# A change to a kernel

A Trainium2 kernel in Tile. Each change is traced through the code before it is run; then its result is given, and at the end why.

## The inputs

From the reference program:

~~~python
D_MODEL = 2048
BATCH = 1
SEQ = 256
DEPTH = 2
CHUNK = 64
N_META = 16
Q_BLOCK = 128
N_MIXERS = 2
RMS_EPS = 1e-6
DA_HEADS = 8
DA_HEAD_DIM = D_MODEL // (2 * DA_HEADS)
DA_V_DIM = 2 * DA_HEAD_DIM
ROPE_THETA = 500000.0
ROPE_DIM = DA_HEAD_DIM // 4
POOL_WINDOWS = (2, 4, 8, 16)
POOL_GROUPS = len(POOL_WINDOWS)
POOL_GROUP_DIM = D_MODEL // POOL_GROUPS
N_ATTN_LAYERS = (DEPTH + 1) // 2
N_POOL_LAYERS = DEPTH // 2
kernel_name = "hybrid_diffattn_pool_streaming_trunk"
_drawn_inputs = setup_inputs
def setup_inputs(seed: int = 0) -> dict:
    key = jax.random.key(seed)
    ks = jax.random.split(key, 16)
    D = D_MODEL
    f = jnp.float32
    nrm = jax.random.normal
    return {
        "x": nrm(ks[0], (BATCH, SEQ, D), f),
        "meta_tokens": nrm(ks[1], (N_META, D), f),
        "pre_norm_g": 1.0 + 0.05 * nrm(ks[2], (DEPTH, D), f),
        "post_norm_g": 1.0 + 0.05 * nrm(ks[3], (DEPTH, D), f),
        "attn_w_in": nrm(ks[4], (N_ATTN_LAYERS, D, 4 * D), f) * D ** -0.5,
        "attn_w_out": nrm(ks[5], (N_ATTN_LAYERS, D, D), f) * D ** -0.5,
        "attn_lambda_q1": 0.1 * nrm(ks[6], (N_ATTN_LAYERS, DA_HEAD_DIM), f),
        "attn_lambda_k1": 0.1 * nrm(ks[7], (N_ATTN_LAYERS, DA_HEAD_DIM), f),
        "attn_lambda_q2": 0.1 * nrm(ks[8], (N_ATTN_LAYERS, DA_HEAD_DIM), f),
        "attn_lambda_k2": 0.1 * nrm(ks[9], (N_ATTN_LAYERS, DA_HEAD_DIM), f),
        "attn_subln_g": 1.0 + 0.05 * nrm(ks[10], (N_ATTN_LAYERS, DA_V_DIM), f),
        "pool_w_in": nrm(ks[11], (N_POOL_LAYERS, D, 2 * D), f) * D ** -0.5,
        "pool_w_group": nrm(ks[12], (N_POOL_LAYERS, POOL_GROUPS, POOL_GROUP_DIM, POOL_GROUP_DIM), f) * POOL_GROUP_DIM ** -0.5,
        "pool_scale": 1.0 + 0.1 * nrm(ks[13], (N_POOL_LAYERS, D), f),
        "pool_w_out": nrm(ks[14], (N_POOL_LAYERS, D, D), f) * D ** -0.5,
    }
def setup_inputs(seed=0):
    import zlib
    import numpy as np
    out = dict(_drawn_inputs(seed))
    spreads = {}
    factors = {}
    for name, (base, spread) in spreads.items():
        noise = np.random.default_rng([zlib.crc32(name.encode()), seed]).standard_normal(out[name].shape)
        drawn = base * np.exp(spread * noise) if base else spread * noise
        out[name] = __import__('jax').numpy.asarray(drawn.astype(out[name].dtype))
    for name, factor in factors.items():
        out[name] = (out[name] * factor).astype(out[name].dtype)
    return out
~~~

## The kernel

This version passes the check below.

~~~python
import math
from contextlib import ExitStack
import numpy as np
import concourse.bass as bass
import concourse.tile as tile
from concourse import mybir
from concourse._compat import with_exitstack
F32 = mybir.dt.float32
F32R = mybir.dt.float32r
AF = mybir.ActivationFunctionType
ALU = mybir.AluOpType
AX = mybir.AxisListType
P = 128
D = 2048
KT = D // P
SEQ = 256
NMETA = 16
L = SEQ + NMETA
CHUNK = 64
NH = 8
DH = 128
ROPE = 32
THETA = 500000.0
EPS = 1e-6
WINDOWS = (2, 4, 8, 16)
LAM_INIT = 0.8 - 0.6 * math.exp(-0.3 * 0)
SCALE = DH ** -0.5
MASKED = -3.0e38
FIRST = (0, 1, 16, 17)
CW = 2048
TOK = ((0, 16), (16, 144), (144, 272))
WIN = (0, 16, 144)
C_PRE0, C_PRE1, C_POST0, C_SCALE, C_SUB, C_LAM, C_END = 0, 16, 32, 48, 64, 66, 70
@with_exitstack
def trunk(ctx: ExitStack, tc: tile.TileContext, first, hT, xt, gpost1, rope, w_in, w_out, p_in, p_grp, p_out, out):
    nc = tc.nc
    dve, act, pool, pe = nc.vector, nc.scalar, nc.gpsimd, nc.tensor
    const = ctx.enter_context(tc.tile_pool(name="const", bufs=1))
    wpool = ctx.enter_context(tc.tile_pool(name="wpool", bufs=3))
    base = ctx.enter_context(tc.tile_pool(name="base", bufs=1))
    psum = ctx.enter_context(tc.tile_pool(name="psum", bufs=8, space=bass.MemoryType.PSUM))
    def bank(name):
        return psum.tile([P, 512], F32, tag="bank", name=name)
    chunks = []
    for h in range(NH):
        for t in (2 * h, 2 * h + 1, 16 + 2 * h, 17 + 2 * h, 32 + 2 * h, 33 + 2 * h):
            chunks.append(w_in[t])
    chunks += [w_in[48 + t] for t in range(KT)]
    chunks += [w_out[t] for t in range(KT)]
    order1 = []
    for t in range(KT):
        order1.append(("u", t))
        if t in (8, 11, 14):
            order1.append(("m", (8, 11, 14).index(t)))
    order1 += [("g", 0), ("g", 1), ("m", 3)] + [("g", t) for t in range(2, KT)]
    for kind, t in order1:
        chunks.append(p_in[t] if kind == "u" else p_in[16 + t] if kind == "g" else p_grp[t])
    chunks += [p_out[t] for t in range(KT)]
    NCH = len(chunks)
    raw, halves, rest = {}, {}, {}
    def load(i, parts=1):
        if i >= NCH or i in raw:
            return
        t = wpool.tile([P, CW], F32, tag="raw", name=f"raw{i}", bufs=2)
        w = CW // parts
        for q in range(parts):
            nc.sync.dma_start(t[:, q * w:(q + 1) * w], chunks[i][:, q * w:(q + 1) * w])
        raw[i] = t
    def split(i, parts=1, dst=None):
        if i >= NCH or i in halves:
            return
        load(i, parts)
        if dst is None:
            hi = wpool.tile([P, CW], F32R, tag="hi", name=f"hi{i}")
            lw = wpool.tile([P, CW], F32R, tag="lo", name=f"lo{i}")
        else:
            hi, lw = dst
        w = CW // parts
        for q in range(parts):
            s = slice(q * w, (q + 1) * w)
            act.copy(hi[:, s], raw[i][:, s])
            rest[i] = dve.tensor_tensor(out=lw[:, s], in0=raw[i][:, s], in1=hi.bitcast(F32)[:, s], op=ALU.subtract)
        halves[i] = (hi, lw)
    cur = [0]
    def fold(f, o):
        n = f.shape[1] // 2
        while n:
            dve.tensor_tensor(out=o.unsqueeze(1) if n == 1 else f[:, 0:n, :], in0=f[:, 0:n, :], in1=f[:, n:2 * n, :], op=ALU.add)
            n //= 2
    def take(ahead=True):
        i = cur[0]
        cur[0] += 1
        split(i)
        if ahead:
            split(i + 1)
            load(i + 2)
        return halves[i]
    def mm3(o, wh, wl, xh, xl, first, last):
        pe.matmul(o, wh, xh, start=first, stop=False)
        pe.matmul(o, wh, xl, start=False, stop=False)
        pe.matmul(o, wl, xh, start=False, stop=last)
    def mm2(ps, wh, wl, x, first, last):
        n = x.shape[-1]
        pe.matmul(ps[:, 0:2 * n], wh, x, start=first, stop=False, skip_group_check=not first)
        pe.matmul(ps[:, 0:n], wl, x[:, 0], start=False, stop=last)
    def busy(n):
        ps = bank("busy")
        for _ in range(n):
            pe.matmul(ps[:, 0:P], ones, ones, start=True, stop=True)
    sp = const.tile([P, C_END], F32, name="sp")
    rp = const.tile([P, 2, L], F32, name="rp")
    ones = const.tile([P, P], F32, name="ones")
    dve.memset(ones, 1.0)
    ident = const.tile([P, P], F32, name="ident")
    pool.memset(ident, 0.0)
    pool.affine_select(out=ident, in_=ident, pattern=[[-1, P]], compare_op=ALU.not_equal, fill=1.0,
                       base=0, channel_multiplier=1)
    warm = const.tile([P, 1], F32, name="warm")
    ones_r = const.tile([P, P], F32R, name="ones_r")
    pool.tensor_copy(ones_r, ones)
    mhalf = const.tile([P, 3], F32, name="mhalf")
    pool.memset(mhalf, -0.5)
    rcol0 = const.tile([P, 3], F32, name="rcol0")
    lamc = const.tile([P, 1], F32, name="lamc")
    class Norm:
        def __init__(self, sq, name, r=None, wait=False):
            self.pb = bank(f"rms_{name}")
            self.name, self.v = name, None
            self.mean(sq)
            if not wait:
                self.power(r)
        def mean(self, sq):
            c = 505 if self.v is None else 508
            for j in range(3):
                self.last = pe.matmul(self.pb[:, c + j:c + j + 1], sq[:, WIN[j]:WIN[j] + P], ones[:, 0:1], start=True, stop=True)
            v = const.tile([P, 3], F32, tag="nv", name=f"v_{self.name}_{c}", bufs=2)
            if self.v is None:
                dve.tensor_scalar(out=v, in0=self.pb[:, c:c + 3], scalar1=1.0 / D, scalar2=EPS, op0=ALU.mult, op1=ALU.add)
            else:
                dve.scalar_tensor_tensor(out=v, in0=self.pb[:, c:c + 3], scalar=1.0 / D, in1=self.v, op0=ALU.mult, op1=ALU.add)
            self.v = v
        def power(self, r=None):
            self.r = r if r is not None else const.tile([P, 3], F32, tag="nr", name=f"r_{self.name}")
            pool.tensor_tensor(out=self.r, in0=self.v, in1=mhalf, op=ALU.pow)
        def spread(self):
            for j, (a, b) in enumerate(TOK):
                self.last = pe.matmul(self.pb[:, a:b], self.r[:, j:j + 1].broadcast_to([P, P]), ident[:, 0:b - a], start=True, stop=True)
            return self.pb[:, 0:L]
    r0 = const.tile([P, L], F32, name="r0")
    xs = base.tile([P, 2, KT, L], F32R, tag="xs", name="xs")
    xh, xl = xs[:, 0], xs[:, 1]
    busy(7)
    x0 = ExitStack()
    xp = x0.enter_context(tc.tile_pool(name="xp", bufs=1))
    sq0 = const.tile([P, L], F32, tag="sq", name="sq0")
    NF = len(FIRST)
    pks = xp.tile([P, C_END + KT * (L + NF * P)], F32, name="pk")
    pk = pks[:, C_END:].rearrange("p (k c) -> p k c", k=KT)
    fhi = base.tile([P, KT, NF, P], F32R, tag="os", name="fhi")
    flo = (base.tile([P, KT // 2, NF, P], F32R, tag="big", name="flo0"), xp.tile([P, KT // 2, NF, P], F32R, name="flo1"))
    ends = [0, C_END + L + P] + [C_END + k * (L + NF * P) for k in (1, 2, 3, 4, 6, 8, 10, 12, 14, 16)]
    for i, (a, b) in enumerate(zip(ends, ends[1:])):
        (act if i in (1, 3) else nc.sync).dma_start(pks[:, a:b], first[:, a:b])
    act.square(warm, ones[:, 0:1])
    pool.tensor_copy(sp, pks[:, 0:C_END])
    load(NF)
    nc.sync.dma_start(rp, rope)
    load(NF + 1)
    acc0 = [bank(f"pq{i}") for i in range(NF + 2)]
    halves[NF] = (wpool.tile([P, CW], F32R, tag="hi", name="hi4"), wpool.tile([P, CW], F32R, tag="lo", name="lo4"))
    def split_part(i, s):
        hi, lw = halves[i]
        act.copy(hi[:, s], raw[i][:, s])
        dve.tensor_tensor(out=lw[:, s], in0=raw[i][:, s], in1=hi.bitcast(F32)[:, s], op=ALU.subtract)
    def run_part(i, a, n):
        for k in range(a, a + n):
            mm3(acc0[i][:, 0:L], halves[i][0][:, k * P:(k + 1) * P], halves[i][1][:, k * P:(k + 1) * P],
                xh[:, k, :], xl[:, k, :], k == 0, k == KT - 1)
    def square0(k):
        act.square(pk[:, k, 0:L], pk[:, k, 0:L])
    for k in range(KT):
        hi, lw = fhi[:, k], flo[k // 8][:, k % 8]
        for i, n in ((0, 1), (1, NF - 1)) if k == 0 else ((0, NF),):
            w = pk[:, k, L + i * P:L + (i + n) * P].rearrange("p (i c) -> p i c", c=P)
            act.copy(hi[:, i:i + n], w)
            dve.tensor_tensor(out=lw[:, i:i + n], in0=w, in1=hi.bitcast(F32)[:, i:i + n], op=ALU.subtract)
            if i == 0:
                g = pks[:, C_PRE0 + k:C_PRE0 + k + 1]
                act.activation(xh[:, k, :], pk[:, k, 0:L], AF.Copy, scale=g)
                dve.scalar_tensor_tensor(out=xl[:, k, :], in0=pk[:, k, 0:L], scalar=g, in1=xh.bitcast(F32)[:, k, :],
                                         op0=ALU.mult, op1=ALU.subtract)
        for i in range(NF):
            o = acc0[i][:, 0:L]
            pe.matmul(o, hi[:, i], xh[:, k, :], start=k == 0, stop=False)
            pe.matmul(o, lw[:, i], xh[:, k, :], start=False, stop=False)
            pe.matmul(o, hi[:, i], xl[:, k, :], start=False, stop=k == KT - 1)
        if k >= 8:
            square0(k - 8)
        if k >= KT - 2:
            split_part(NF, slice((k - KT + 2) * (CW // 2), (k - KT + 3) * (CW // 2)))
    load(NF + 2)
    s8 = pk[:, :, 0:L]
    fold(s8[:, 0:8], s8[:, 0])
    for k in range(8, KT):
        square0(k)
    fold(s8[:, 8:KT], s8[:, 8])
    t = dve.tensor_tensor(out=sq0, in0=s8[:, 0], in1=s8[:, 8], op=ALU.add)
    with tc.issue_after(t.ins):
        split(NF + 1)
    load(NF + 3)
    run_part(NF, 0, 8)
    norm0 = Norm(sq0, "pre0", rcol0)
    run_part(NF, 8, 5)
    r0c = dve.tensor_copy(r0, norm0.spread())
    dve.tensor_tensor(out=rp[:, 0, :], in0=rp[:, 0, :], in1=r0, op=ALU.mult)
    dve.tensor_tensor(out=rp[0:ROPE, 1, :], in0=rp[0:ROPE, 1, :], in1=r0[0:ROPE, :], op=ALU.mult)
    lp = const.tile([P, 2], F32, name="lp")
    dve.tensor_tensor(out=lp, in0=sp[:, C_LAM:C_LAM + 2], in1=sp[:, C_LAM + 2:C_LAM + 4], op=ALU.mult)
    run_part(NF, 13, 3)
    with tc.issue_after(r0c.ins):
        split(NF + 2)
    psl = bank("psl")
    pe.matmul(psl[:, 0:2], ones, lp, start=True, stop=True)
    le = const.tile([P, 2], F32, name="le")
    act.activation(le, psl[:, 0:2], AF.Exp)
    dve.scalar_tensor_tensor(out=lamc, in0=le[:, 0:1], scalar=LAM_INIT, in1=le[:, 1:2], op0=ALU.add, op1=ALU.subtract)
    run_part(NF + 1, 0, KT)
    x0.close()
    l0 = ExitStack()
    att = l0.enter_context(tc.tile_pool(name="att", bufs=1))
    os_ = base.tile([P, 2, KT, L], F32R, tag="os", name="os")
    oh, ol = os_[:, 0], os_[:, 1]
    on = base.tile([P, KT, L], F32, tag="big", name="on")
    ssb = att.tile([P, NH, L], F32, name="ssb")
    sub = const.tile([P, 2], F32, name="sub")
    dve.tensor_scalar(out=sub, in0=sp[:, C_SUB:C_SUB + 2], scalar1=1.0 - LAM_INIT, scalar2=None, op0=ALU.mult)
    def proj(ps, n0, n1, rh, rl, mid=None, at=KT // 2):
        wh, wl = take()
        for k in range(KT):
            mm3(ps[:, 0:n1 - n0], wh[:, k * P:(k + 1) * P], wl[:, k * P:(k + 1) * P],
                rh[:, k, n0:n1], rl[:, k, n0:n1], k == 0, k == KT - 1)
            if mid and k == at:
                mid()
    SWAP = [(i + ROPE // 2) % ROPE for i in range(ROPE)]
    class Head:
        pass
    def qk_evac(hd, i, ps):
        dve.tensor_tensor(out=hd.qk[:, i, :], in0=ps[:, 0:L], in1=rp[:, 0, :], op=ALU.mult)
        dve.stream_shuffle(hd.sw[:, i, :], ps[0:ROPE, 0:L], SWAP)
    def qk_split(hd, s):
        dve.tensor_tensor(out=hd.sw[:, s, :], in0=hd.sw[:, s, :],
                          in1=rp[0:ROPE, 1:2, :].broadcast_to([ROPE, 2, L]), op=ALU.mult)
        dve.tensor_tensor(out=hd.qk[0:ROPE, s, :], in0=hd.qk[0:ROPE, s, :], in1=hd.sw[:, s, :], op=ALU.add)
        act.copy(hd.qkh[:, s, :], hd.qk[:, s, :])
        hd.done = dve.tensor_tensor(out=hd.qkl[:, s, :], in0=hd.qk[:, s, :], in1=hd.qkh.bitcast(F32)[:, s, :], op=ALU.subtract)
    def v_evac(hd, j, ps):
        act.copy(hd.vT[:, j, :], ps[:, 0:L])
    vA = att.tile([96, 256], F32R, name="vA")
    tA = att.tile([96, L], F32R, name="tA")
    pool.memset(vA.bitcast(F32), 0.0)
    pool.memset(tA.bitcast(F32), 0.0)
    def v_turn(hd):
        pA, pB = bank(f"vA{hd.h}"), bank(f"vB{hd.h}")
        for j in range(2):
            pe.transpose(pB[:, j * P:(j + 1) * P], hd.vT[:, j, 16:144], ident)
            pe.transpose(pB[:, 256 + j * P:256 + (j + 1) * P], hd.vT[:, j, 144:272], ident)
            pe.transpose(pA[:, j * P:(j + 1) * P], hd.vT[:, j, 0:P], ident)
        hd.vh = att.tile([P, 2, 256], F32R, name=f"vh{hd.h}", tag="vh")
        hd.vl = att.tile([P, 2, 256], F32R, name=f"vl{hd.h}", tag="vl")
        for j in range(2):
            r = rcol0[:, j + 1:j + 2]
            act.activation(hd.vh[:, j, :], pB[:, 256 * j:256 * j + 256], AF.Copy, scale=r)
            dve.scalar_tensor_tensor(out=hd.vl[:, j, :], in0=pB[:, 256 * j:256 * j + 256], scalar=r,
                                     in1=hd.vh.bitcast(F32)[:, j, :], op0=ALU.mult, op1=ALU.subtract)
        r = rcol0[0:NMETA, 0:1]
        for o in (0, 32):
            act.activation(vA[o:o + NMETA, :], pA[0:NMETA, 0:256], AF.Copy, scale=r)
        dve.scalar_tensor_tensor(out=vA[64:64 + NMETA, :], in0=pA[0:NMETA, 0:256], scalar=r,
                                 in1=vA.bitcast(F32)[0:NMETA, :], op0=ALU.mult, op1=ALU.subtract)
    def scores(hd, mid=None):
        h = hd.h
        hd.a = []
        for b, (q0, q1) in enumerate(TOK):
            nk, nq = q1, q1 - q0
            if b == 0:
                ps = bank(f"s{h}_0")
                pe.matmul(ps[:, 0:64], hd.qm.rearrange("p m t k -> p (m t k)"),
                          hd.qs[:, :, 2:4, 0:NMETA].rearrange("p t m k -> p m t k"), start=True, stop=True)
                s0 = att.tile([NMETA, 2, NMETA], F32, name=f"s0_{h}", tag="s0")
                for m in range(2):
                    c, r = 32 * m, 64 * m
                    dve.tensor_copy(s0[:, m, :], ps[r:r + NMETA, c:c + NMETA])
                    dve.tensor_tensor(out=s0[:, m, :], in0=s0[:, m, :], in1=ps[r:r + NMETA, c + NMETA:c + 2 * NMETA], op=ALU.add)
                    dve.tensor_tensor(out=s0[:, m, :], in0=s0[:, m, :], in1=ps[r + 32:r + 32 + NMETA, c:c + NMETA], op=ALU.add)
                S = [s0[:, m, :] for m in range(2)]
            else:
                pss = [bank(f"s{h}_{b}_{m}") for m in range(2)]
                S = []
                for m in range(2):
                    o = pss[m][:, 0:nk]
                    qs, ks = slice(q0, q0 + P), slice(0, nk)
                    if b == 1:
                        mm2(pss[m], hd.qkh[:, m, qs], hd.qkl[:, m, qs], hd.qs[:, :, 2 + m, ks], True, True)
                    else:
                        pe.matmul(o, hd.qkh[:, m, qs], hd.qkh[:, 2 + m, ks], start=True, stop=False)
                        pe.matmul(o, hd.qkh[:, m, qs], hd.qkl[:, 2 + m, ks], start=False, stop=False)
                        pe.matmul(o, hd.qkl[:, m, qs], hd.qkh[:, 2 + m, ks], start=False, stop=True)
                    S.append(o)
            mx = att.tile([P, 2], F32, name=f"mx{h}_{b}", tag=f"mx{b}")
            e = att.tile([P, 2, nk], F32, name=f"e{h}_{b}", tag=f"e{b}")
            if b == 0:
                dve.reduce_max(mx[0:nq, :], s0, axis=AX.X)
            elif b == 2:
                for m in range(2):
                    dve.memset(pss[m][0:CHUNK, nk - CHUNK:nk], MASKED)
                    dve.reduce_max(mx[:, m:m + 1], S[m], axis=AX.X)
            else:
                for m in range(2):
                    act.copy(e[:, m, :], pss[m][:, nk:2 * nk])
                    dve.tensor_tensor(out=e[:, m, :], in0=S[m], in1=e[:, m, :], op=ALU.add)
                S = [e[:, m, :] for m in range(2)]
                dve.memset(e[0:CHUNK, :, nk - CHUNK:nk], MASKED)
                dve.reduce_max(mx, e, axis=AX.X)
            if b == 2 and mid:
                mid()
            dve.tensor_scalar(out=mx[0:nq, :], in0=mx[0:nq, :], scalar1=-SCALE, scalar2=None, op0=ALU.mult)
            z = att.tile([P, 2], F32, name=f"z{h}_{b}", tag=f"z{b}")
            for m in range(2):
                act.activation(e[0:nq, m, :], S[m], AF.Exp, bias=mx[0:nq, m:m + 1], scale=SCALE, accum_out=z[0:nq, m:m + 1])
            dve.reciprocal(z[0:nq, :], z[0:nq, :])
            dve.tensor_tensor(out=z[0:nq, 1:2], in0=z[0:nq, 1:2], in1=lamc[0:nq, :], op=ALU.mult)
            act.activation(e[0:nq, 1, :], e[0:nq, 1, :], AF.Copy, scale=z[0:nq, 1:2])
            A = att.tile([P, max(nk, P)], F32, name=f"a{h}_{b}", tag=f"a{b}")
            dve.scalar_tensor_tensor(out=A[0:nq, 0:nk], in0=e[0:nq, 0, :], scalar=z[0:nq, 0:1], in1=e[0:nq, 1, :],
                                     op0=ALU.mult, op1=ALU.subtract)
            hd.a.append(A)
    def a_turn(hd):
        h = hd.h
        pA, pB = bank(f"aA{h}"), bank(f"aB{h}")
        pe.transpose(pB[:, 256:384], hd.a[2][:, 144:272], ident)
        pe.transpose(pB[:, 0:128], hd.a[1][:, 16:144], ident)
        pe.transpose(pB[:, 128:256], hd.a[2][:, 16:144], ident)
        pe.transpose(pA[0:NMETA, 0:16], hd.a[0][0:NMETA, 0:NMETA], ident[0:NMETA, 0:NMETA])
        pe.transpose(pA[:, 16:144], hd.a[1][:, 0:P], ident)
        pe.transpose(pA[:, 144:272], hd.a[2][:, 0:P], ident)
        hd.t = att.tile([P, 2, 384], F32R, name=f"t{h}", tag="t")
        hd.th, hd.tl = hd.t[:, 0], hd.t[:, 1]
        act.copy(hd.th, pB[:, 0:384])
        dve.tensor_tensor(out=hd.tl, in0=pB[:, 0:384], in1=hd.th.bitcast(F32), op=ALU.subtract)
        for o in (0, 64):
            act.copy(tA[o:o + NMETA, :], pA[0:NMETA, 0:L])
        dve.tensor_tensor(out=tA[32:32 + NMETA, :], in0=pA[0:NMETA, 0:L], in1=tA.bitcast(F32)[0:NMETA, :], op=ALU.subtract)
    def values(hd):
        h = hd.h
        hd.sq = att.tile([P, 2, L], F32, name=f"sq{h}", tag="e2")
        for j in range(2):
            s = slice(j * P, (j + 1) * P)
            po = bank(f"o{h}_{j}")
            pe.matmul(po[:, 0:L], vA[:, s], tA, start=True, stop=False)
            mm3(po[:, 16:272], hd.vh[:, 0, s], hd.vl[:, 0, s], hd.th[:, 0:256], hd.tl[:, 0:256], False, False)
            mm2(po[:, 144:400], hd.vh[:, 1, s], hd.vl[:, 1, s], hd.t[:, :, 256:384], False, True)
            act.copy(hd.sq[:, j, 144:272], po[:, 272:400])
            dve.tensor_tensor(out=po[:, 144:272], in0=po[:, 144:272], in1=hd.sq[:, j, 144:272], op=ALU.add)
            act.square(hd.sq[:, j, :], po[:, 0:L])
            act.activation(on[:, 2 * h + j, :], po[:, 0:L], AF.Copy, scale=sub[:, j:j + 1])
        dve.tensor_tensor(out=hd.sq[:, 0, :], in0=hd.sq[:, 0, :], in1=hd.sq[:, 1, :], op=ALU.add)
        hd.sh = att.tile([P, 2, L], F32R, name=f"sh{h}", tag="sh")
        act.copy(hd.sh[:, 0, :], hd.sq[:, 0, :])
        dve.tensor_tensor(out=hd.sh[:, 1, :], in0=hd.sq[:, 0, :], in1=hd.sh.bitcast(F32)[:, 0, :], op=ALU.subtract)
    def sums(hd):
        ps = bank(f"sn{hd.h}")
        pe.matmul(ps[:, 0:L], ones_r, hd.sh[:, 0, :], start=True, stop=False)
        pe.matmul(ps[:, 0:L], ones_r, hd.sh[:, 1, :], start=False, stop=True)
        dve.tensor_scalar(out=ssb[:, hd.h, :], in0=ps[:, 0:L], scalar1=1.0 / (2 * DH), scalar2=EPS, op0=ALU.mult, op1=ALU.add)
    def silu_gate(g, ps):
        gs = att.tile([P, L], F32, name=f"gs{g}", tag="gs", bufs=2)
        dve.tensor_tensor(out=gs, in0=ps[:, 0:L], in1=r0, op=ALU.mult)
        act.activation(gs, gs, AF.Silu)
        return gs
    def gate(g, gs):
        dve.tensor_tensor(out=on[:, g, :], in0=on[:, g, :], in1=ssb[:, g // 2, :], op=ALU.mult)
        dve.tensor_tensor(out=on[:, g, :], in0=on[:, g, :], in1=gs, op=ALU.mult)
        act.copy(oh[:, g, :], on[:, g, :])
        dve.tensor_tensor(out=ol[:, g, :], in0=on[:, g, :], in1=oh.bitcast(F32)[:, g, :], op=ALU.subtract)
    def after_proj(slot, ps):
        h, i = divmod(slot, 6)
        if slot == 7:
            scores(heads[0], lambda: split(cur[0] + 1))
            v_turn(heads[0])
        if h < NH:
            hd = heads[h]
            if i < 4:
                qk_evac(hd, i, ps)
                if i % 2:
                    qk_split(hd, slice(i - 1, i + 1))
                if i == 1:
                    act.copy(hd.qm, hd.qs[:, :, 0:2, 0:32].rearrange("p t m k -> p m t k"))
            else:
                v_evac(hd, i - 4, ps)
        else:
            gs = silu_gate(slot - NH * 6, ps)
        ph, pi = divmod(slot - 6, 6)
        if ph == 0:
            pi = pi - 1 if pi > 1 else -1
        if 0 <= ph < NH:
            hd = heads[ph]
            if pi == 0:
                scores(hd)
                v_turn(hd)
            elif pi == 2:
                a_turn(hd)
            elif pi == 3:
                values(hd)
            elif pi == 4 + (ph == NH - 1):
                sums(hd)
                if ph >= NH - 2:
                    s = ssb[:, 0:NH - 1, :] if ph == NH - 2 else ssb[:, NH - 1:NH, :]
                    act.activation(s.rearrange("p h t -> p (h t)"), s.rearrange("p h t -> p (h t)"), AF.Sqrt)
        q, odd = divmod(slot - (NH * 6 - 1), 2)
        if 0 <= q < NH and not odd:
            dve.reciprocal(ssb[:, q, :], ssb[:, q, :])
        if h >= NH:
            gate(slot - NH * 6, gs)
    heads = [Head() for _ in range(NH)]
    cur[0] = 6
    for slot in range(NH * 6 + KT):
        if slot < NH * 6:
            h, i = divmod(slot, 6)
            hd = heads[h]
            if i == 0:
                hd.h = h
                hd.qk = att.tile([P, 4, L], F32, name=f"qk{h}", tag="qk")
                hd.qs = att.tile([P, 2, 4, L], F32R, name=f"qs{h}", tag="qs")
                hd.qkh, hd.qkl = hd.qs[:, 0], hd.qs[:, 1]
                hd.qm = att.tile([P, 2, 2, 32], F32R, name=f"qm{h}", tag="qm")
                hd.sw = att.tile([ROPE, 4, L], F32, name=f"sw{h}", tag="sw")
                hd.vT = att.tile([P, 2, L], F32, name=f"vT{h}", tag="vT")
        if slot < 6:
            ps = acc0[slot]
        else:
            ps = bank(f"p{slot}")
            proj(ps, 0, L, xh, xl)
        if slot == 0:
            i7 = cur[0] + 1
            load(i7)
            halves[i7] = (wpool.tile([P, CW], F32R, tag="hi", name=f"hi{i7}"), wpool.tile([P, CW], F32R, tag="lo", name=f"lo{i7}"))
            act.copy(halves[i7][0], raw[i7])
        elif slot == NF:
            rest[i7] = dve.tensor_tensor(out=halves[i7][1], in0=raw[i7], in1=halves[i7][0].bitcast(F32), op=ALU.subtract)
        elif slot == NF + 2:
            with tc.issue_after(heads[0].done.ins):
                split(cur[0] + 1)
        elif slot != NF + 3:
            split(cur[0] + 1)
        load(cur[0] + 2)
        with tc.issue_after(rest[cur[0]].ins):
            after_proj(slot, ps)
    l0.close()
    yg = base.tile([P, KT, L], F32, tag="big", name="yg")
    l1 = ctx.enter_context(tc.tile_pool(name="l1", bufs=1))
    h1 = l1.tile([P, KT, L], F32, tag="h1", name="h1")
    for q in range(4):
        nc.sync.dma_start(h1[:, 4 * q:4 * q + 4, :], hT[:, 4 * q:4 * q + 4, :])
    gp1 = l1.tile([P, D], F32, name="gp1")
    nc.sync.dma_start(gp1, gpost1.broadcast_to([P, D]))
    sqy = const.tile([P, L], F32, tag="sq", name="sqy")
    sqz = const.tile([P, L], F32, name="sqz")
    NS = 4
    IU = cur[0] + KT
    ms = base.tile([P, 2, 2, CW], F32R, tag="xs", name="ms")
    ht = l1.tile([P, 2, D], F32, tag="ht", name="ht")
    rcol = const.tile([P, 3], F32, name="rcol")
    norm = []
    for m in range(KT):
        ps = bank(f"py{m}")
        proj(ps, 0, L, oh, ol, (lambda: norm.append(Norm(sqy, "post0", wait=True))) if m == KT - 1 else None, KT - 3)
        if m == KT - 1:
            split(IU + 3)
            break
        t = sqy if m == 0 else l1.tile([P, L], F32, tag="tmp", name=f"sqy{m}", bufs=2)
        act.square(t, ps[:, 0:L])
        if m:
            dve.tensor_tensor(out=sqy, in0=sqy, in1=t, op=ALU.add)
        act.activation(yg[:, m, :], ps[:, 0:L], AF.Copy, scale=sp[:, C_POST0 + m:C_POST0 + m + 1])
        if m in (5, 8, 11):
            q = (5, 8, 11).index(m)
            raw[IU + q] = l1.tile([P, CW], F32, tag="rawu", name=f"rawu{q}")
            nc.sync.dma_start(raw[IU + q], chunks[IU + q])
        elif m == 13:
            load(IU + 3)
        elif m == 14:
            split(IU + 2)
        elif m in (7, 10):
            q = (7, 10).index(m)
            split(IU + q, dst=(ms[:, 0, q, :], ms[:, 1, q, :]))
    norm = norm[0]
    tb = [bank(f"yt{i}") for i in range(4)]
    def turn_y(g, j0=0, j1=4):
        q, b = divmod(g, 2)
        for j in range(j0, j1):
            i = pe.transpose(tb[g % 4][:, j * P:(j + 1) * P], yg[:, 4 * q + j, TOK[b + 1][0]:TOK[b + 1][1]], ident)
        if j1 == 4 and g < 4:
            turned(g, dve.tensor_copy if g in (1, 2) else act.copy)
        return i
    def turned(g, copy):
        q, b = divmod(g, 2)
        copy(ht[:, b, 4 * q * P:(4 * q + 4) * P], tb[g % 4])
    act.square(sqz, ps[:, 0:L])
    turn_y(0)
    t = turn_y(1, 0, 2)
    with tc.issue_after(t.ins):
        norm.mean(sqz)
    t = act.activation(yg[:, m, :], ps[:, 0:L], AF.Copy, scale=sp[:, C_POST0 + m:C_POST0 + m + 1])
    norm.power(rcol)
    with tc.issue_after(norm.last.ins):
        turn_y(1, 2, 4)
        turn_y(2)
        t = turn_y(3)
    with tc.issue_after(t.ins):
        pr = norm.spread()
        t = norm.last
    with tc.issue_after(t.ins):
        for g in range(4, 8):
            t = turn_y(g)
    hs = base.tile([P, 2, KT, L], F32R, tag="os", name="hs")
    hh, hl = hs[:, 0], hs[:, 1]
    r1 = l1.tile([P, L], F32, name="r1")
    prs = l1.tile([P, L], F32, name="prs")
    def un0(t):
        return NMETA - WINDOWS[t // 4]
    i0 = cur[0]
    cur[0] += NS
    load(i0 + NS)
    accu = [bank(f"pu{t}") for t in range(NS)]
    def u_part(t, k):
        w, n0 = halves[i0 + t], un0(t)
        mm3(accu[t][:, 0:L - n0], w[0][:, k * P:(k + 1) * P], w[1][:, k * P:(k + 1) * P],
            hh[:, k, n0:L], hl[:, k, n0:L], k == 0, k == KT - 1)
    hhs, add = [], None
    for k in range(KT):
        with (tc.issue_after(add.ins) if add else ExitStack()):
            dve.tensor_tensor(out=yg[:, k, :], in0=yg[:, k, :], in1=prs if k else pr, op=ALU.mult)
            if k == 0:
                act.copy(prs, pr)
            add = dve.tensor_tensor(out=h1[:, k, :], in0=h1[:, k, :], in1=yg[:, k, :], op=ALU.add)
        g = sp[:, C_PRE1 + k:C_PRE1 + k + 1]
        with (tc.issue_after(hhs[-1].ins) if hhs else ExitStack()):
            hhs.append(act.activation(hh[:, k, :], h1[:, k, :], AF.Copy, scale=g))
        t = dve.scalar_tensor_tensor(out=hl[:, k, :], in0=h1[:, k, :], scalar=g, in1=hh.bitcast(F32)[:, k, :],
                                     op0=ALU.mult, op1=ALU.subtract)
        if k < 4:
            with tc.issue_after(hhs[-1].ins):
                turned(4 + k, act.copy)
        for u in range(NS):
            u_part(u, k)
        if k == 9:
            with tc.issue_after(hhs[-1].ins), tc.issue_after(t.ins):
                split(cur[0], 2)
    sq1 = const.tile([P, L], F32, tag="sq", name="sq1")
    yf, hf = yg.rearrange("p k t -> p (k t)"), h1.rearrange("p k t -> p (k t)")
    for q in range(4):
        s = slice(4 * q * L, 4 * (q + 1) * L)
        with tc.issue_after(hhs[min(4 * q + 7, KT - 1)].ins):
            act.square(yf[:, s], hf[:, s])
    load(cur[0] + 1)
    with tc.issue_after(rest[cur[0]].ins):
        fold(yg, sq1)
    mx = base.tile([P, KT, SEQ], F32, tag="big", name="mx")
    zs = base.tile([P, 2, KT, SEQ], F32R, tag="xs", name="zs")
    zh, zl = zs[:, 0], zs[:, 1]
    def pooled(t, ps):
        w, n0 = WINDOWS[t // 4], un0(t)
        n = L - n0
        u = l1.tile([P, L], F32, tag="u", name=f"u{t}", bufs=2)
        dve.tensor_tensor(out=u[:, 0:n], in0=ps[:, 0:n], in1=r1[:, n0:L], op=ALU.mult)
        s, step, m = u, 1, n
        while step < w:
            s2 = l1.tile([P, L], F32, tag=f"s{step % 3}", name=f"s{t}_{step}")
            dve.tensor_tensor(out=s2[:, 0:m - step], in0=s[:, step:m], in1=s[:, 0:m - step], op=ALU.add)
            s, m, step = s2, m - step, step * 2
        df = l1.tile([P, SEQ], F32, tag="df", name=f"df{t}")
        dve.scalar_tensor_tensor(out=df, in0=s[:, m - SEQ:m], scalar=1.0 / w, in1=u[:, n - SEQ:n], op0=ALU.mult, op1=ALU.subtract)
        act.copy(zh[:, t, :], df)
        dve.tensor_tensor(out=zl[:, t, :], in0=df, in1=zh.bitcast(F32)[:, t, :], op=ALU.subtract)
    def mixing(gi):
        wh, wl = take()
        for j in range(4):
            ps = bank(f"pm{gi}_{j}")
            for k in range(4):
                c = k * 512 + j * P
                mm2(ps, wh[:, c:c + P], wl[:, c:c + P], zs[:, :, 4 * gi + k, :], k == 0, k == 3)
            m = 4 * gi + j
            sc = sp[:, C_SCALE + m:C_SCALE + m + 1]
            act.activation(mx[:, m, :], ps[:, SEQ:2 * SEQ], AF.Copy, scale=sc)
            dve.scalar_tensor_tensor(out=mx[:, m, :], in0=ps[:, 0:SEQ], scalar=sc, in1=mx[:, m, :], op0=ALU.mult, op1=ALU.add)
    def gate1(t, ps):
        gs = l1.tile([P, L], F32, tag="u", name=f"gs1_{t}", bufs=2)
        act.copy(gs[:, 0:SEQ], ps[:, SEQ:2 * SEQ])
        dve.tensor_tensor(out=gs[:, 0:SEQ], in0=ps[:, 0:SEQ], in1=gs[:, 0:SEQ], op=ALU.add)
        dve.tensor_tensor(out=gs[:, 0:SEQ], in0=gs[:, 0:SEQ], in1=r1[:, NMETA:L], op=ALU.mult)
        act.activation(gs[:, 0:SEQ], gs[:, 0:SEQ], AF.Silu)
        dve.tensor_tensor(out=mx[:, t, :], in0=mx[:, t, :], in1=gs[:, 0:SEQ], op=ALU.mult)
        act.copy(zh[:, t, :], mx[:, t, :])
        dve.tensor_tensor(out=zl[:, t, :], in0=mx[:, t, :], in1=zh.bitcast(F32)[:, t, :], op=ALU.subtract)
    i0 = NCH - 4
    late, norm1 = [], []
    for kind, t in order1:
        if kind == "u":
            if t >= NS:
                accu.append(bank(f"pu{t}"))
                proj(accu[t], un0(t), L, hh, hl, (lambda: norm1.append(Norm(sq1, "pre1"))) if t == NS + 1 else None)
                if t == NS + 1:
                    act.copy(r1, norm1[0].spread())
                    for i in range(t):
                        pooled(i, accu[i])
                if t >= NS + 1:
                    pooled(t, accu[t])
            if t == 7:
                xtok = l1.tile([P, 2, D], F32, tag="h1", name="xtok")
                for b in range(2):
                    nc.sync.dma_start(xtok[:, b, :], xt[b * P:(b + 1) * P, :])
            if t in (12, 13):
                b = t - 12
                with tc.issue_after(rest[cur[0]].ins):
                    for c in (slice(0, D // 2), slice(D // 2, D)):
                        dve.scalar_tensor_tensor(out=ht[:, b, c], in0=ht[:, b, c], scalar=rcol[:, b + 1:b + 2],
                                                 in1=xtok[:, b, c], op0=ALU.mult, op1=ALU.add)
        elif kind == "m":
            mixing(t)
        else:
            ps = bank(f"pv{t}")
            wh, wl = take()
            for k in range(KT):
                mm2(ps, wh[:, k * P:(k + 1) * P], wl[:, k * P:(k + 1) * P], hs[:, :, k, NMETA:L], k == 0, k == KT - 1)
            if t == 8:
                rawx = l1.tile([P, 2, CW], F32, tag="h1", name="rawx")
                for q in range(2):
                    raw[i0 + q] = rawx[:, q, :]
                    nc.sync.dma_start(raw[i0 + q], chunks[i0 + q])
            if t < 2:
                late.append((t, ps))
            else:
                for a_ in late:
                    gate1(*a_)
                late = []
                gate1(t, ps)
    y = base.tile([P, 2, D], F32, tag="big", name="y")
    part_s = const.tile([P, 2, 5], F32, name="part_s")
    rf = const.tile([P, 2], F32, name="rf")
    def out_mm(ps, b, kq, wh, wl, c0=0, cn=512):
        for j in range(4):
            k = 4 * kq + j
            c = slice(512 * j + c0, 512 * j + c0 + cn)
            s = slice(b * P, b * P + P)
            pe.matmul(ps, zh[:, k, s], wh[:, c], start=k == 0, stop=False)
            pe.matmul(ps, zh[:, k, s], wl[:, c], start=False, stop=False)
            pe.matmul(ps, zl[:, k, s], wh[:, c], start=False, stop=k == KT - 1)
    def out_evac(ps, b, i, c0, cn):
        junk = l1.tile([P, 512], mybir.dt.bfloat16, name=f"junk{b}_{i}", tag="junk")
        act.activation(junk[:, 0:cn], ps[:, 0:cn], AF.Square, accum_out=part_s[:, b, i:i + 1])
        def scaled():
            dve.tensor_tensor(out=y[:, b, c0:c0 + cn], in0=ps[:, 0:cn], in1=gp1[:, c0:c0 + cn], op=ALU.mult)
        return scaled
    def out_store(b, y_last):
        r = rf[:, b:b + 1]
        dve.reduce_sum(r, part_s[:, b, :], axis=AX.X)
        dve.tensor_scalar(out=r, in0=r, scalar1=1.0 / D, scalar2=EPS, op0=ALU.mult, op1=ALU.add)
        pool.tensor_tensor(out=r, in0=r, in1=mhalf[:, 0:1], op=ALU.pow)
        y_last()
        for c in (slice(0, 256), slice(256, 768), slice(768, 1280), slice(1280, D)):
            dve.scalar_tensor_tensor(out=ht[:, b, c], in0=y[:, b, c], scalar=r, in1=ht[:, b, c],
                                     op0=ALU.mult, op1=ALU.add)
            nc.sync.dma_start(out[b * P:(b + 1) * P, c], ht[:, b, c])
    es = base.tile([P, 2, 2, CW], F32R, tag="os", name="es")
    eh, el = es[:, 0], es[:, 1]
    for n in range(3):
        pst = [bank(f"pz{n}_{b}") for b in range(2)]
        for kq in range(4):
            w = take()
            for b in range(2):
                out_mm(pst[b], b, kq, *w)
            if kq == 1 and n < 2:
                q = n
                split(i0 + q, dst=(eh[:, q, :], el[:, q, :]))
        for b in range(2):
            out_evac(pst[b], b, n, 512 * n, 512)()
    for q in range(2, 4):
        split(i0 + q)
    for b in range(2):
        for c in range(2):
            ps = bank(f"pz3_{b}_{c}")
            for kq in range(4):
                out_mm(ps[:, 0:256], b, kq, *halves[i0 + kq], 256 * c, 256)
            scaled = out_evac(ps, b, 3 + c, 1536 + 256 * c, 256)
            if c == 0:
                scaled()
        out_store(b, scaled)
def _tiles(w):
    n = w.shape[1] // P
    return np.ascontiguousarray(w.reshape(KT, P, n, P).transpose(2, 1, 0, 3)).reshape(n, P, CW)
def _cols(v):
    return np.ascontiguousarray(np.asarray(v).reshape(-1, P).T)
def _rope_consts():
    pos = np.arange(L, dtype=np.float32)
    inv = np.float32(THETA) ** (-np.arange(0, ROPE, 2, dtype=np.float32) / np.float32(ROPE))
    ang = (pos[:, None] * inv[None, :].astype(np.float32)).astype(np.float32)
    c, s = np.cos(ang).T.astype(np.float32), np.sin(ang).T.astype(np.float32)
    r = np.zeros((P, 2, L), np.float32)
    r[:, 0] = 1.0
    r[0:ROPE, 0] = np.concatenate([c, c])
    r[0:ROPE, 1] = np.concatenate([-s, s])
    return r
def kernel(x, meta_tokens, pre_norm_g, post_norm_g, attn_w_in, attn_w_out, attn_lambda_q1, attn_lambda_k1,
           attn_lambda_q2, attn_lambda_k2, attn_subln_g, pool_w_in, pool_w_group, pool_scale, pool_w_out):
    import concourse.bacc as bacc
    from concourse.bass_utils import run_bass_kernel_spmd
    A = np.asarray
    h = np.concatenate([A(meta_tokens), A(x)[0]], axis=0)
    hT = np.ascontiguousarray(h.T.reshape(KT, P, L).transpose(1, 0, 2))
    w_in = _tiles(A(attn_w_in)[0])
    small = np.concatenate([
        _cols(A(pre_norm_g)[0]), _cols(A(pre_norm_g)[1]), _cols(A(post_norm_g)[0]), _cols(A(pool_scale)[0]),
        _cols(A(attn_subln_g)[0]), _cols(A(attn_lambda_q1)[0]), _cols(A(attn_lambda_q2)[0]),
        _cols(A(attn_lambda_k1)[0]), _cols(A(attn_lambda_k2)[0])], axis=1)
    arrays = {
        "first": np.ascontiguousarray(np.concatenate([small, np.concatenate(
            [hT] + [w_in[c].reshape(P, KT, P) for c in FIRST], axis=2).reshape(P, -1)], axis=1)),
        "hT": hT,
        "xt": np.ascontiguousarray(A(x)[0]),
        "gpost1": np.ascontiguousarray(A(post_norm_g)[1:2]),
        "rope": _rope_consts(),
        "w_in": w_in,
        "w_out": _tiles(A(attn_w_out)[0]),
        "p_in": _tiles(A(pool_w_in)[0]),
        "p_grp": np.ascontiguousarray(A(pool_w_group)[0].reshape(4, 4, P, 512).transpose(0, 2, 1, 3)).reshape(4, P, CW),
        "p_out": np.ascontiguousarray(
            A(pool_w_out)[0].reshape(4, 4, P, 4, 512).transpose(3, 0, 2, 1, 4)).reshape(16, P, CW),
    }
    nc = bacc.Bacc("TRN2", target_bir_lowering=False, num_devices=1, dynamic_dma_scratch_size=1024)
    args = [nc.dram_tensor(f"in_{n}", a.shape, mybir.dt.from_np(a.dtype), kind="ExternalInput").ap()
            for n, a in arrays.items()]
    args.append(nc.dram_tensor("out_0", (SEQ, D), F32, kind="ExternalOutput").ap())
    with tile.TileContext(nc) as tc:
        trunk(tc, *args)
    r = run_bass_kernel_spmd(nc, [{f"in_{n}": a for n, a in arrays.items()}], core_ids=[0])
    return r.results[0]["out_0"].reshape(1, SEQ, D)
~~~

## The check

Each version is built for the chip and then run in the instruction-level simulator with its race detector on. The run must end, and the outputs must be finite and agree with the reference within bounds. A version can fail by a data race, a semaphore race, a deadlock, NaN or inf, wrong values, a read of memory that it has not written, or a refusal by the build. The simulator fills memory that was never written with NaN and refuses most reads of bytes that still belong to an earlier tile. Tile gives a tile its slot at its first write; tiles of one tag take their slots in the order in which the code first writes them, while other ready work may be reordered; a deadlock over slots is found when the kernel is built.

## Change 1, to the kernel above

~~~diff
--- before.py
+++ after.py
@@ -159,8 +159,9 @@
     fhi = base.tile([P, KT, NF, P], F32R, tag="os", name="fhi")
     flo = (base.tile([P, KT // 2, NF, P], F32R, tag="big", name="flo0"), xp.tile([P, KT // 2, NF, P], F32R, name="flo1"))
     ends = [0, C_END + L + P] + [C_END + k * (L + NF * P) for k in (1, 2, 3, 4, 6, 8, 10, 12, 14, 16)]
-    for i, (a, b) in enumerate(zip(ends, ends[1:])):
-        (act if i in (1, 3) else nc.sync).dma_start(pks[:, a:b], first[:, a:b])
+    pool.tensor_copy(pks[:, ends[3]:ends[3] + 1], pks[:, 0:1])
+    for a, b in zip(ends, ends[1:]):
+        nc.sync.dma_start(pks[:, a:b], first[:, a:b])
     act.square(warm, ones[:, 0:1])
     pool.tensor_copy(sp, pks[:, 0:C_END])
     load(NF)
@@ -647,6 +648,8 @@
     y = base.tile([P, 2, D], F32, tag="big", name="y")
     part_s = const.tile([P, 2, 5], F32, name="part_s")
     rf = const.tile([P, 2], F32, name="rf")
+    rm = const.tile([P, 2], F32, name="rm")
+    diag = const.tile([P, P], F32, name="diag")
     def out_mm(ps, b, kq, wh, wl, c0=0, cn=512):
         for j in range(4):
             k = 4 * kq + j
@@ -661,13 +664,26 @@
         def scaled():
             dve.tensor_tensor(out=y[:, b, c0:c0 + cn], in0=ps[:, 0:cn], in1=gp1[:, c0:c0 + cn], op=ALU.mult)
         return scaled
+    def out_mean(b, n):
+        dve.reduce_sum(rm[:, b:b + 1], part_s[:, b, 0:n], axis=AX.X)
+        dve.tensor_scalar(out=rm[:, b:b + 1], in0=rm[:, b:b + 1], scalar1=1.0 / D, scalar2=EPS, op0=ALU.mult, op1=ALU.add)
     def out_store(b, y_last):
+        i = 3 + b
         r = rf[:, b:b + 1]
-        dve.reduce_sum(r, part_s[:, b, :], axis=AX.X)
-        dve.tensor_scalar(out=r, in0=r, scalar1=1.0 / D, scalar2=EPS, op0=ALU.mult, op1=ALU.add)
-        pool.tensor_tensor(out=r, in0=r, in1=mhalf[:, 0:1], op=ALU.pow)
+        act.activation(r, part_s[:, b, i:i + 1], AF.Sqrt, scale=1.0 / D, bias=rm[:, b:b + 1])
         y_last()
-        for c in (slice(0, 256), slice(256, 768), slice(768, 1280), slice(1280, D)):
+        dve.reciprocal(r, r)
+        if b:
+            c = slice(0, 512)
+            po = [bank(f"po{q}")[:, 0:256] for q in range(2)]
+            for q in range(2):
+                pe.matmul(po[q], ident, ht[:, b, 256 * q:256 * q + 256], start=True, stop=False)
+            act.activation(diag, ident, AF.Copy, scale=r)
+            for q in range(2):
+                pe.matmul(po[q], diag, y[:, b, 256 * q:256 * q + 256], start=False, stop=True)
+                act.copy(ht[:, b, 256 * q:256 * q + 256], po[q])
+            act.dma_start(out[b * P:(b + 1) * P, c], ht[:, b, c])
+        for c in (slice(512, 768), slice(768, 1280), slice(1280, 1792), slice(1792, D)) if b else (slice(0, 512), slice(512, 1280), slice(1280, D)):
             dve.scalar_tensor_tensor(out=ht[:, b, c], in0=y[:, b, c], scalar=r, in1=ht[:, b, c],
                                      op0=ALU.mult, op1=ALU.add)
             nc.sync.dma_start(out[b * P:(b + 1) * P, c], ht[:, b, c])
@@ -687,12 +703,16 @@
     for q in range(2, 4):
         split(i0 + q)
     for b in range(2):
-        for c in range(2):
+        n = 512 >> b
+        for c in range(0, 512, n):
             ps = bank(f"pz3_{b}_{c}")
             for kq in range(4):
-                out_mm(ps[:, 0:256], b, kq, *halves[i0 + kq], 256 * c, 256)
-            scaled = out_evac(ps, b, 3 + c, 1536 + 256 * c, 256)
-            if c == 0:
+                out_mm(ps[:, 0:n], b, kq, *halves[i0 + kq], c, n)
+            i = 3 + c // n
+            if i == 3 + b:
+                out_mean(b, i)
+            scaled = out_evac(ps, b, i, 1536 + c, n)
+            if i < 3 + b:
                 scaled()
         out_store(b, scaled)
 def _tiles(w):
~~~

### Trace

1. The diff, hunk by hunk.
 - Hunk 1 adds `pool.tensor_copy(pks[:, ends[3]:ends[3] + 1], pks[:, 0:1])` ahead of the load loop, and puts all the `first` loads on `nc.sync`. It touches the SBUF tile `pks` of pool `xp`.
 - Hunk 2 adds the `const` tiles `rm` [P, 2] and `diag` [P, P].
 - Hunk 3 adds `out_mean`. It rewrites `out_store` with a Sqrt plus reciprocal, and for b = 1 with two PSUM tiles `po0` and `po1` and a store from the ACT queue.
 - Hunk 4 changes the last loop to `n = 512 >> b`, and so changes the `part_s` columns used.

2. Hunk 1, the numbers. `C_END` is 70, `L` is 272, `NF` is 4 and `P` is 128. One k block is 272 + 512 = 784 columns. So `ends` starts 0, 470, 854, 1638, 2422. The added copy therefore writes column 1638 and reads column 0. Column 1638 is the first column of trip 3, which loads 1638:2422. Column 0 belongs to trip 0, which loads 0:470.

3. Who writes column 0 of `pks` before that read? The tile is created by `pks = xp.tile([P, C_END + KT * (L + NF * P)], F32, name="pk")`. Between that line and the copy there are only the tile calls for `fhi` and `flo` and the Python list `ends`. None of them issues an instruction on `pks`. The only later writers of column 0 are the loads in `for a, b in zip(ends, ends[1:]):`, and the first of these, `nc.sync.dma_start(pks[:, 0:470], ...)` in effect, comes after the copy in the code.

4. Could the scheduler place the load first, so that the copy reads loaded data? Dependencies are taken in traced order. The copy reads column 0 and the later load writes column 0, which is a write after read, so the load must wait for the copy. Tile keeps that order on every schedule. The order that would supply the value is the reverse one, and nothing asks for it. The copy is also the first write of `pks`, so it is the instruction at which the tile gets its slot; at that moment no byte of the slot has been written through this tile.

5. Does another tile's earlier data fill those bytes? `xp` is opened after `const`, `wpool` and `base`, which stay open, and no pool has been closed before it. The earlier instructions write `ones`, `ident`, `ones_r`, `mhalf` and the PSUM tile of `busy(7)`. None of them is in `xp`. The bytes are therefore untouched memory, which the simulator holds as NaN.

6. Does the bad value travel on? Column 1638 receives it, and trip 3 then overwrites 1638:2422 after waiting for the copy (write after write). `pool.tensor_copy(sp, pks[:, 0:C_END])` runs after trip 0 has landed and reads real data. So the NaN would not reach the output. The read itself remains: the added instruction takes its only input from 128 never-written words, and the check counts a read of memory the version has not written as a failure.

7. Hunk 1, the rest. Moving trips 1 and 3 from ACT to SP only changes the issuing queue; the ranges still abut from 0 to the end, and the consumers depend on the loads through the tile. The Trainium skill's DMA page says that all issuing engines feed the same 16 DMA engines, so no engine's data path is lost. This part closes.

8. Hunk 4 by hand. For b = 0, n = 512 and c is 0 only. Then i = 3, `i == 3 + b` holds, and `out_mean(0, 3)` sums `part_s[:, 0, 0:3]`, which the three earlier `out_evac` calls wrote. `out_evac` writes column 3, and `i < 3` is false, so `scaled` is left for `y_last`, which covers 1536:2048. For b = 1, n = 256. At c = 0, i = 3: the mean is skipped, column 3 is written, and `3 < 4` scales 1536:1792. At c = 256, i = 4: `out_mean(1, 4)` sums columns 0 to 3, and column 4 is written. Column 4 of b = 0 is never written, and it is never read either.

9. `out_store`. For b = 0 the Sqrt takes `part_s[:, 0, 3]` times 1/D plus `rm[:, 0]`, which already holds the other three sums over D plus EPS. The total is the mean square plus EPS. For b = 1 it uses column 4 in the same way. `dve.reciprocal(r, r)` then gives the inverse root. `rm` and `rf` are written before they are read.

10. The PSUM path for b = 1. `po0` and `po1` are separate bank tiles, 256 fp32 columns each. Each opens with `start=True` on `ident` times `ht`, and closes with `diag` times `y`, without start. The Trainium skill's PSUM page says a first-flag matmul clears its whole bank; here each bank carries one group, so the interleaving of q = 0 and q = 1 does no harm. `diag` is `ident` scaled per partition by `r`, so `diag.T @ y` is y by rows times r, added to `ht`. The copy to `ht` and the ACT store come after the stop. Operands are fp32 in SBUF and the outputs are in PSUM, which suits the engine.

11. Store coverage. For b = 0: 0:512, 512:1280, 1280:2048. For b = 1: 0:512 from ACT, then 512:768, 768:1280, 1280:1792, 1792:2048. Each output column is stored once. The new constants add 512 bytes per partition for `diag` and a little for `rm`; the growth is small.

12. Weighing. The tail hunks hold up arithmetically and in their banks. The fault is in hunk 1: its copy, the first access to `pks`, reads column 0 before any instruction has written it, on every schedule, since the load is forced behind it. A report as NaN met on the way is the nearer alternative, because the bytes hold NaN, but the cause and the first event is the unwritten read. The forecast is a failure by a read of never-written memory, early in the run.

Verdict before the run: it reads memory that it has not written, or goes out of bounds (chance of passing: 6 in 100).

### Result

The version read memory that it had not written, or went out of bounds.

~~~text
RuntimeError: Attempt to read data for sbuf tensor pk_97 (id: 18) accessed memory that's uninitialized
~~~

## Trying a fix

Steps 3 to 5 of the trace found this fault. The tensor `pk_97` in the message is likely the tile `pks`, named "pk". Its column 0 is read by the added `pool.tensor_copy` before trip 0 writes it. The repair traces that copy after trip 0 and before trip 3.

~~~diff
--- before.py
+++ after.py
@@ -160,7 +160,8 @@
     flo = (base.tile([P, KT // 2, NF, P], F32R, tag="big", name="flo0"), xp.tile([P, KT // 2, NF, P], F32R, name="flo1"))
     ends = [0, C_END + L + P] + [C_END + k * (L + NF * P) for k in (1, 2, 3, 4, 6, 8, 10, 12, 14, 16)]
-    pool.tensor_copy(pks[:, ends[3]:ends[3] + 1], pks[:, 0:1])
     for a, b in zip(ends, ends[1:]):
         nc.sync.dma_start(pks[:, a:b], first[:, a:b])
+        if a == 0:
+            pool.tensor_copy(pks[:, ends[3]:ends[3] + 1], pks[:, 0:1])
     act.square(warm, ones[:, 0:1])
     pool.tensor_copy(sp, pks[:, 0:C_END])
~~~

The copy now depends on the load of columns 0:470, so it reads landed data. Trip 3 still waits for the copy, then overwrites column 1638, so that load stays behind the first, as the change set out. No wait cycle arises, since trip 0 precedes trip 3 on the same queue. No tile is added. The remaining risk is a second fault in the rewritten tail, which the early stop hid, but steps 8 to 11 hold there. Chance of passing: 92 in 100.

The patched version passed the check.

The run confirms that the copy now reads loaded data and that the tail rewrite passes with it; no run tested a hunk alone, and the patched version was not run on a chip. The patch cures the fault and takes back nothing of the change. Trip 3 now truly waits for trip 0 to land, so it gives up their overlap, which the copy is there to prevent. Any point after trip 0 and before trip 3 would serve.

## Why change 1 failed

The deciding rule is the check's refusal of unwritten reads, applied to the code's order: Tile holds a load that is traced later behind the read and never feeds it. Before the change, the first read of `pks` was traced after the loop that loads it.

On a chip (not run) the fetched value would be stale, but the load of 1638:2422 overwrites the only column that receives it, and Tile orders that load after the copy. By the code, only the checker objects to the value.

The trace in hindsight. The forecast was right for the right cause. Steps 3 and 4 decided it. Step 3 has one false detail: "only the tile calls for `fhi` and `flo` and the Python list `ends`" leaves out `pk = pks[:, C_END:].rearrange(...)`, which also stands between; it issues no instruction, so the finding stands. Recounted, the boundaries 470, 854, 1638 and 2422 hold, as do the `part_s` columns and the store slices. The result settles the doubt between an unwritten-read report and a NaN report. The patched version keeps the tail hunks and passes, which agrees with steps 8 to 11 closing them.

To carry over. When an added instruction reads a tile, even a copy added only to order loads, check that a write filling the bytes it reads is traced before it: Tile orders a later write to those bytes behind the read, and never supplies its data to it.
